# A change to a kernel

A Trainium2 kernel in Tile. Each change is traced through the code before it is run; then its result is given, and at the end why.

## The inputs

From the reference program:

~~~python
D_MODEL = 1024
BATCH = 1
SEQ = 256
DEPTH = 1
ATT_HEADS = 8
ATT_HEAD_DIM = D_MODEL // ATT_HEADS
ATT_WIDTH = ATT_HEADS * ATT_HEAD_DIM
MOBA_BLOCK = 256
MOBA_TOPK = 3
Q_CHUNK = 16
REL_BUCKETS = 32
REL_MAX_DIST = 128
ML_HEADS = 4
ML_HEAD_DIM = D_MODEL // ML_HEADS
ML_WIDTH = ML_HEADS * ML_HEAD_DIM
ML_CHUNK = 64
CONV_WIDTH = 4
EPS = 1e-6
NEG_INF = -1e30
SPLIT = [ATT_WIDTH] * 4 + [ML_WIDTH] * 5 + [ML_HEADS, ML_HEADS] + [D_MODEL, D_MODEL]
D_IN = sum(SPLIT)
SPLIT_IDX = tuple(int(i) for i in np.cumsum(SPLIT)[:-1])
kernel_name = 'moba_mlstm_gated_hybrid'
_drawn_inputs = setup_inputs
def setup_inputs(seed: int = 0) -> dict:
    key = jax.random.key(seed)
    ks = jax.random.split(key, 18)
    f32 = jnp.float32
    def nrm(k, shape, s):
        return jax.random.normal(k, shape, f32) * s
    D = D_MODEL
    return {
        'x': nrm(ks[0], (BATCH, SEQ, D), 1.0),
        'c': nrm(ks[1], (BATCH, D), 1.0),
        'w_ada': nrm(ks[2], (DEPTH, D, 3 * D), 0.5 * D ** -0.5),
        'b_ada': nrm(ks[3], (DEPTH, 3 * D), 0.02),
        'norm_w': 1.0 + nrm(ks[4], (DEPTH, D), 0.02),
        'w_in': nrm(ks[5], (DEPTH, D, D_IN), D ** -0.5),
        'q_norm_w': 1.0 + nrm(ks[6], (DEPTH, ATT_HEAD_DIM), 0.02),
        'k_norm_w': 1.0 + nrm(ks[7], (DEPTH, ATT_HEAD_DIM), 0.02),
        'rel_bias': nrm(ks[8], (REL_BUCKETS, ATT_HEADS), 0.5),
        'conv_w': nrm(ks[9], (DEPTH, CONV_WIDTH, 2 * ML_WIDTH), CONV_WIDTH ** -0.5),
        'conv_b': nrm(ks[10], (DEPTH, 2 * ML_WIDTH), 0.02),
        'b_igate': nrm(ks[11], (DEPTH, ML_HEADS), 0.1),
        'b_fgate': jnp.linspace(3.0, 6.0, ML_HEADS, dtype=f32)[None, :] + nrm(ks[12], (DEPTH, ML_HEADS), 0.1),
        'ml_norm_w': 1.0 + nrm(ks[13], (DEPTH, ML_WIDTH), 0.02),
        'w_att_proj': nrm(ks[14], (DEPTH, ATT_WIDTH, D), ATT_WIDTH ** -0.5),
        'w_ml_proj': nrm(ks[15], (DEPTH, ML_WIDTH, D), ML_WIDTH ** -0.5),
        'w_out': nrm(ks[16], (DEPTH, D, D), D ** -0.5),
    }
def setup_inputs(seed=0):
    import zlib
    import numpy as np
    out = dict(_drawn_inputs(seed))
    spreads = {}
    factors = {'b_ada': 3.751,
     'norm_w': 8.0,
     'q_norm_w': 8.0,
     'k_norm_w': 8.0,
     'rel_bias': 2.821,
     'conv_b': 8.0,
     'b_igate': 8.0,
     'ml_norm_w': 8.0}
    for name, (base, spread) in spreads.items():
        noise = np.random.default_rng([zlib.crc32(name.encode()), seed]).standard_normal(out[name].shape)
        drawn = base * np.exp(spread * noise) if base else spread * noise
        out[name] = __import__('jax').numpy.asarray(drawn.astype(out[name].dtype))
    for name, factor in factors.items():
        out[name] = (out[name] * factor).astype(out[name].dtype)
    return out
~~~

## The kernel

This version passes the check below. Parts that the changes do not touch are left out, as marked.

~~~python
import math
from contextlib import ExitStack
import concourse.bass as bass
import concourse.tile as tile
from concourse import mybir
from concourse._compat import with_exitstack
from concourse.masks import make_identity
F32 = mybir.dt.float32
F32R = mybir.dt.float32r
AF = mybir.ActivationFunctionType
OP = mybir.AluOpType
AX = mybir.AxisListType
D = 1024
S = 256
KT = 8
AH, AD = 8, 128
MH, MD = 4, 256
EPS = 1e-6
NEG = -1e30
BUCKETS = 32
RING, WS_AT = 1152, 80
COL = dict(qa=0, ka=1024, va=2048, za=3072, qm=4096, km=5120, vm=6144, zm=7168, om=8192,
           ig=9216, fg=9220, ga=9224, gm=10248)
D_IN = 11272
P_NW, P_SH, P_SC, P_GT, NPRM = 0, 8, 16, 24, 32
# ... lines 26 to 31 left out
WARM = 1
KX = 248
NR = 1536 + KX + 8
def rel_bucket_starts():
    first, ratio = BUCKETS // 2, math.log(128 / (BUCKETS // 2))
    out = []
    for dist in range(S):
        if dist < first:
            out.append(dist)
        else:
            out.append(min(first + int(math.log(dist / first) / ratio * (BUCKETS - first) + 1e-9),
                           BUCKETS - 1))
    return out
@with_exitstack
def tile_hybrid(ctx: ExitStack, tc: tile.TileContext, x, c, params, params2, rel_t, w_row, ada_mod, ada_gate,
                w_in, w_att_proj, w_ml_proj, w_out, out):
    nc = tc.nc
    PS = bass.MemoryType.PSUM
# ... lines 50 to 55 left out
    consts = ctx.enter_context(tc.tile_pool(name="consts", bufs=1))
    rawp = ctx.enter_context(tc.tile_pool(name="rawp", bufs=6))
    dram = ctx.enter_context(tc.tile_pool(name="dram", bufs=1, space=bass.MemoryType.DRAM))
    ctx.enter_context(tc.manual_schedule())
    ident = consts.tile([128, 128], F32, name="ident")
    ones = consts.tile([128, 128], F32, name="ones")
    prm = consts.tile([128, NPRM], F32, name="prm")
    prm2 = consts.tile([128, NPRM2], F32, name="prm2")
    relT = consts.tile([AH, BUCKETS], F32, name="relT")
    rvec = consts.tile([AH, 384], F32, name="rvec")
    hTh = consts.tile([128, KT, S], F32R, name="hTh")
    hTl = consts.tile([128, KT, S], F32R, name="hTl")
    Ab = consts.tile([128, KT], F32, name="Ab")
    Bb = consts.tile([128, KT], F32, name="Bb")
    b1 = consts.tile([128, KT], F32, name="b1")
    mhalf = consts.tile([128, 16], F32, name="mhalf")
    qns = consts.tile([128, 1], F32, name="qns")
    ssx = consts.tile([128, 2], F32, name="ssx")
    rsx = consts.tile([128, 2], F32, name="rsx")
    rvd = dram.tile([32, AH, 384], F32, name="rvd")
    bgt = prm2[:36, P_G:P_G + 1]
    p1 = ExitStack()
    ph = p1.enter_context(tc.tile_pool(name="ph1", bufs=1, reuse_waits="tile"))
    pp = p1.enter_context(tc.tile_pool(name="ps1", bufs=1, space=PS))
    xt = ph.tile([128, 2, D], F32, name="xt")
    xnT = ph.tile([128, KT, S], F32, name="xnT")
# ... lines 82 to 91 left out
    adat, wrow, wsp, hf = {}, {}, {}, {}
    def load_ada(k):
        t = ph.tile([128, 2, D], F32, name="adat", bufs=4)
        for s in (1, 0):
            nc.sync.dma_start(t[:, s], ada_mod[k, s])
        adat[k] = t
    def load_row(k):
        t = rawp.tile([128, 2048], F32, name="raw")
        for c0, c1 in ((0, 512), (512, NR)) if k < 4 else ((0, NR),):
            nc.sync.dma_start(t[:, c0:c1], w_row[k, :, c0:c1])
        wrow[k] = t
    def modulation(k):
        kc = slice(k, k + 1)
        for s, m, b, r in ((1, prm[:, P_NW + k:P_NW + k + 1], b1[:, kc], Ab), (0, 1.0, prm[:, P_SH + k:P_SH + k + 1], Bb)):
            nc.vector.tensor_tensor_reduce(sq[:, 1], adat[k][:, s], cb, m, b, OP.mult, OP.add, r[:, kc])
    sums = {}
    def modulation_sum(k, s):
        if s:
            sums[k] = ph.tile([128, 2], F32, name="sums", bufs=2)
        nc.vector.tensor_tensor_reduce(sq[:, 1], adat[k][:, s], cb, 1.0, 0.0, OP.mult, OP.add, sums[k][:, s:s + 1])
    def modulation_scale(k):
        kc = slice(k, k + 1)
        nc.scalar.activation(Ab[:, kc], sums[k][:, 1:2], AF.Identity, scale=prm[:, P_NW + k:P_NW + k + 1], bias=b1[:, kc])
    def modulation_shift(k):
        kc = slice(k, k + 1)
        nc.scalar.activation(Bb[:, kc], sums[k][:, 0:1], AF.Identity, bias=prm[:, P_SH + k:P_SH + k + 1])
    def modulate(k, parts="ij"):
        kc = slice(k, k + 1)
        if "i" in parts:
            nc.scalar.activation(hTh[:, k], xnT[:, k], AF.Identity, scale=Ab[:, kc], bias=Bb[:, kc])
        if "j" not in parts:
            return
        hf[k] = ph.tile([128, S], F32, name="hf", bufs=2)
        nc.scalar.activation(hf[k], xnT[:, k], AF.Identity, scale=Ab[:, kc], bias=Bb[:, kc])
    def modulate_low(k):
        nc.vector.tensor_tensor(hTl[:, k], hf[k], hTh[:, k].bitcast(F32), op=OP.subtract)
    def split_hi(k, c0, c1, copy=nc.scalar.copy):
        if k not in wsp:
            wsp[k] = (ph.tile([128, NR], F32R, name="wrh", bufs=3), ph.tile([128, NR], F32R, name="wrl", bufs=3))
        copy(wsp[k][0][:, c0:c1], wrow[k][:, c0:c1])
    def split_low(k, e, c0, c1):
        h, l = wsp[k]
        cs = slice(c0, c1)
        e.tensor_tensor(l[:, cs], wrow[k][:, cs], h[:, cs].bitcast(F32), op=OP.subtract)
    def mm_row(k, ch, passes=(0, 1, 2)):
        h, l = wsp[k]
        n = 512 if ch < 3 else NR - 1536
        cs = slice(ch * 512, ch * 512 + n)
        ops = ((hTh, h), (hTl, h), (hTh, l)) if ch else ((hTh, h), (hTh, l), (hTl, h))
        for i in passes:
            a, b = ops[i]
            for t in range(2):
                nc.tensor.matmul(pm[ch][:, t], a[:, k, t * 128:(t + 1) * 128], b[:, cs],
                                 start=k == 0 and i == 0 and (ch < 3 or t == 0),
                                 stop=k == KT - 1 and i == 2 and (ch < 3 or t == 1), skip_group_check=ch == 3)
    lp = [0]
    def next_loads(n):
        while n and lp[0] < len(P1_LOADS):
            (load_ada if P1_LOADS[lp[0]][0] == "A" else load_row)(int(P1_LOADS[lp[0]][1]))
            lp[0] += 1
            n -= 1
    next_loads(4)
    diag = ph.tile([128, 2, 128], F32, name="diag")
    sq = ph.tile([128, 2, D], F32, name="sq")
    cb = ph.tile([128, D], F32, name="cb")
    pp.tile([128, 512], F32, name="aux1")
    pp.tile([128, 1024], F32, name="pm1")
    pp.tile([128, 512], F32, name="pg")
    pw = pp.tile([128, 2, 512], F32, name="warm", tag="pm0")
    def keep_clock(n):
        for _ in range(n):
            nc.tensor.matmul(pw[:, 0, 0:128], ident, ident, start=True, stop=True)
    keep_clock(WARM)
    pc = [pp.tile([128, 512], F32, name="pc0", tag="pg"), pp.tile([128, D], F32, name="pc1", tag="pm2")]
    for n in range(2):
        nc.tensor.matmul(pc[n][:, 0:512], ones[0:1, :], crow[:, n * 512:(n + 1) * 512], start=True, stop=True)
    def root(t):
        nc.gpsimd.tensor_tensor(rsx[:, t:t + 1], ssx[:, t:t + 1], mhalf[:, 0:1], op=OP.pow)
    nc.vector.tensor_tensor_reduce(sq[:, 0], xt[:, 0], xt[:, 0], 1.0 / D, EPS, OP.mult, OP.add, ssx[:, 0:1])
    root(0)
    nc.scalar.activation(sq[:, 1], xt[:, 1], AF.Square, scale=1.0 / 32, accum_out=ssx[:, 1:2])
    nc.gpsimd.tensor_scalar(ssx[:, 1:2], ssx[:, 1:2], EPS, None, op0=OP.add)
    root(1)
    for n in range(2):
        nc.vector.tensor_copy(cb[:, n * 512:(n + 1) * 512], pc[n][:, 0:512])
    nc.vector.scalar_tensor_tensor(b1, prm[:, P_SC:P_SC + 8], 1.0, prm[:, P_NW:P_NW + 8], op0=OP.add, op1=OP.mult)
    for t in range(2):
        nc.scalar.activation(diag[:, t], ident, AF.Copy, scale=rsx[:, t:t + 1])
    xps = {}
    def x_transposes(kp):
        pa = pp.tile([128, 2, 256], F32, name="xps", tag=("pm1", "aux1", "pg", "aux1")[kp])
        for t in range(2):
            for kk in range(2):
                k = 2 * kp + kk
                o, v = pa[:, kk, t * 128:(t + 1) * 128], xt[:, t, k * 128:(k + 1) * 128]
                nc.tensor.matmul(o, v, diag[:, t], start=t == 0 and kk == 0, stop=t == 1 and kk == 1,
                                 skip_group_check=True)
        xps[kp] = pa
    def x_copy(kp):
        nc.scalar.copy(xnT[:, 2 * kp:2 * kp + 2, :], xps[kp])
    pm = [None, None, None, None]
    def open_banks(last):
        if last:
            pm[3] = pp.tile([128, 2, NR - 1536], F32, name="pg")
        for i in () if last else (0, 1, 2):
            pm[i] = pp.tile([128, 2, 512], F32, name=f"pm{i}", tag=f"pm{i}")
    def some(*what):
        return lambda k: [mm_row(k, ch, (i,)) for ch, i in what]
    def rel_prep(part):
        bk = rel_bucket_starts()
        for b in range(8 * part, 8 * part + 8):
            ds_ = [d for d in range(S) if bk[d] == b]
            m0, m1 = 255 - max(ds_), 255 - min(ds_) + 1
            nc.gpsimd.tensor_copy(rvec[:, m0:m1], relT[:, b:b + 1].to_broadcast([AH, m1 - m0]))
    def late_params():
        nc.sync.dma_start(prm2, params2)
    def q_scale():
        nc.vector.tensor_scalar(qns, prm2[:, P_QN:P_QN + 1], AD ** -0.5, None, op0=OP.mult)
    def rel_write():
        nc.sync.dma_start(rvd.rearrange("b h m -> h b m"), rvec[:, None, :].to_broadcast([AH, 32, 384]))
    for step in P1_STEPS:
        op, k = step[0], int(step[1])
        if op == "L":
            next_loads(k)
        else:
            dict(C=modulation, H=modulate, R=rel_prep, K=keep_clock, T=x_transposes, t=x_copy, B=open_banks,
                 w=lambda k: split_hi(k, 0, 512), x=lambda k: split_hi(k, 512, 1024), y=lambda k: split_hi(k, 1024, NR),
                 U=lambda k: split_low(k, nc.vector, 0, 512), z=lambda k: split_low(k, nc.vector, 512, 1024),
# ... lines 220 to 222 left out
                 P=lambda k: mm_row(k, 0), Q=lambda k: mm_row(k, 1, (0, 1)), q=lambda k: mm_row(k, 1, (2,)),
                 N=lambda k: mm_row(k, 2), M=lambda k: mm_row(k, 3),
                 n=some((2, 0), (2, 1), (3, 0), (3, 1)), m=some((2, 2), (3, 2)),
                 e=some((0, 0), (0, 1), (0, 2), (1, 0), (1, 1), (1, 2), (2, 0), (2, 1), (3, 0), (3, 1), (2, 2), (3, 2))
                 )[op](k)
    chunks = []
    def seg(kind, src, c0, name, stat=None):
        for hf in range(2):
            chunks.append(dict(kind=kind, src=src, c0=c0, half=hf, n=512, name=name, stat=stat))
    chunks.append(dict(kind="tok", src=win, c0=COL["ka"] + KX, half=1, n=512 - KX, name="ka", stat=None))
    seg("tok", win, COL["va"], "va")
    seg("ws", win, COL["za"], "za")
    seg("ws", win, COL["qm"], "qm")
    seg("ws", win, COL["km"], "km")
    seg("ws", watt, 0, "att", "ya")
    seg("tok", win, COL["zm"], "zm")
    seg("tok", win, COL["vm"], "vm")
    seg("tok", win, COL["om"], "om")
    seg("ws", win, COL["ga"], "ga")
    seg("ws", win, COL["gm"], "gm")
    seg("ws", wml, 0, "ml", "ym")
    seg("tok", wout, 0, "out", "y")
    NCH = len(chunks)
    NG = 4 * NCH
    C = {}
    for i, ch in enumerate(chunks):
        C[ch["name"], ch["half"]] = i
    def done(name, half):
        return 4 * (C[name, half] + 1)
    loads = []
    raw_of = {}
    last_use = {}
    def add_load(fn):
        loads.append(fn)
        return len(loads) - 1
    def raw_tile():
        return rawp.tile([128, 2048], F32, name="raw")
    rawt = {}
    def mk_single(c0, n, q):
        def f():
            t = raw_tile()
            v = t.rearrange("p (k n) -> p k n", k=4)
            nc.sync.dma_start(v[:, :, 0:n], win[:, 4 * q:4 * q + 4, c0:c0 + n])
            return v
        return f
    def mk_pair(src, c0, kp):
        def f():
            t = raw_tile()
            v = t.rearrange("p (k n) -> p k n", k=2)
            nc.sync.dma_start(v, src[:, 2 * kp:2 * kp + 2, c0:c0 + 1024])
            return v
        return f
    NSINGLE = 3
    GSEG = ("att", "zm", "vm", "om")
    gate_loads = []
    for i, ch in enumerate(chunks):
        if i < NSINGLE:
            for q in range(2):
                li = add_load(mk_single(ch["c0"] + 512 * ch["half"], ch["n"], q))
                for g in (2 * q, 2 * q + 1):
                    raw_of[4 * i + g] = (li, slice(2 * (g % 2), 2 * (g % 2) + 2), slice(0, ch["n"]))
                last_use[li] = 4 * i + 2 * q + 1
        elif ch["half"] == 0:
            if ch["name"] in GSEG:
                gate_loads.append(add_load(mk_pair(ada_gate, 0, len(gate_loads))))
            for kp in range(4):
                li = add_load(mk_pair(ch["src"], ch["c0"], kp))
                for hf in range(2):
                    raw_of[4 * (i + hf) + kp] = (li, slice(0, 2), slice(hf * 512, hf * 512 + 512))
                last_use[li] = 4 * (i + 1) + kp
    xload = add_load(lambda: None)
    issued = [0]
    def issue(n):
        while issued[0] < min(n, len(loads) - 1):
            rawt[issued[0]] = loads[issued[0]]()
            issued[0] += 1
    issue(2)
# ... lines 300 to 304 left out
    hl = ctx.enter_context(tc.tile_pool(name="hl", bufs=1, reuse_waits="tile"))
    ps = ctx.enter_context(tc.tile_pool(name="ps", bufs=1, space=PS, reuse_waits="tile"))
    SL = {}
    FREE = {'s2': 112, 's1': 96, 's4': 48}
    def free(tag):
        if tag in FREE:
            hl.tile([128, FREE.pop(tag)], F32, name="free_" + tag, bufs=1)
    def slot(tag, shape, dt, name):
        free(tag)
        return hl.tile(shape, dt, name=name, tag=tag, bufs=1)
    def aux(shape):
        return ps.tile(shape, F32, name="aux", bufs=4)
    whl = {}
    HB = 5
    pool_lo = set()
    for nm in ("qm", "km"):
        for hf in range(2):
            pool_lo.update((done(nm, hf) + 3, done(nm, hf) + 4))
    def split(g, between=()):
        li, ks, cs = raw_of[g]
        w = rawt[li][:, ks, cs]
        n = chunks[g // 4]["n"]
        at0 = WS_AT if chunks[g // 4]["kind"] == "ws" else 0
        h = hl.tile([128, RING], F32R, name="wh", bufs=HB)[:, at0:at0 + 1024].rearrange("p (k n) -> p k n", k=2)[:, :, 0:n]
        l = hl.tile([128, RING], F32R, name="wl", bufs=HB)[:, at0:at0 + 1024].rearrange("p (k n) -> p k n", k=2)[:, :, 0:n]
        nc.scalar.copy(h, w)
        for fn, a in between:
            fn(*a)
        e = nc.gpsimd if g in pool_lo else nc.vector
        e.tensor_tensor(l, w, h.bitcast(F32), op=OP.subtract)
        whl[g] = (h, l)
    hooks, hooks_between = {}, {}
    def at(step, fn, *a):
        hooks.setdefault(step, []).append((fn, a))
    def between(step, fn, *a):
        hooks_between.setdefault(step, []).append((fn, a))
    T = {}
    def qk_evac(ps_t, which, half, c0=0, n=512):
        if which + "t" not in T:
            T[which + "t"] = slot("s0" if which == "q" else "s1", [128, 2, 2, 512], F32, which + "t")
            T[which + "T"] = slot("s2" if which == "q" else "s3", [128, AH, S], F32, which + "T")
        nc.scalar.copy(T[which + "t"][:, half, :, c0:c0 + n], ps_t[:, :, 0:n])
    def qk_ms(which, half):
        sqt = hl.tile([128, 2, 512], F32, name="sqt", tag="scr", bufs=2)
        nc.scalar.activation(sqt, T[which + "t"][:, half], AF.Square)
        ms = hl.tile([128, 8], F32, name="ms", bufs=4)
        nc.vector.tensor_reduce(ms, sqt.rearrange("p t (h d) -> p (t h) d", d=AD), axis=AX.X, op=OP.add)
        nc.gpsimd.tensor_scalar(ms, ms, 1.0 / AD, EPS, op0=OP.mult, op1=OP.add)
        nc.gpsimd.tensor_tensor(ms, ms, mhalf[:, 0:8], op=OP.pow)
        T["ms", which, half] = ms
    def qk_norm(which, half):
        v = T[which + "t"][:, half].rearrange("p t (h d) -> p (t h) d", d=AD)
        nc.vector.tensor_tensor(v, v, T["ms", which, half].unsqueeze(2).to_broadcast([128, 8, AD]), op=OP.mult)
    def qk_T(which, half):
        tok, dst = T[which + "t"], T[which + "T"]
        sc = qns if which == "q" else prm2[:, P_KN:P_KN + 1]
        for h0 in (4 * half, 4 * half + 2):
            pa = aux([128, 2, 256])
            for hh in range(2):
                for t in range(2):
                    nc.tensor.transpose(pa[:, hh, t * 128:(t + 1) * 128],
                                        tok[:, half, t, (h0 % 4 + hh) * 128:(h0 % 4 + hh + 1) * 128], ident)
            nc.scalar.activation(dst[:, h0:h0 + 2, :], pa, AF.Copy, scale=sc)
    def bias_read():
        L = 384
        Tb = slot("bias", [128, AH, S], F32, "Tb")
        for a in range(4):
            src = bass.AP(tensor=rvd.tensor, offset=rvd.offset + 127 - 32 * a,
                          ap=[[AH * L - 1, 32], [L, AH], [1, S]])
            nc.sync.dma_start(Tb[32 * a:32 * a + 32], src)
        T["Tb"] = Tb
    f = slice(32, 36)
    def gates_evac():
        gt = hl.tile([128, 2, 2, 32], F32, name="gt")
        nc.gpsimd.memset(gt, 0.0)
        nc.scalar.copy(gt[:, :, :, 0:4], pm[3][:, :, KX:KX + 8].rearrange("p t (g h) -> p t g h", g=2))
        T["gt"] = gt.rearrange("p t g h -> p t (g h)")
    def gates_0():
        G = slot("s6", [36, 8, S], F32, "G")
        T["G"] = G
        pa = aux([36, S])
        for t in range(2):
            nc.tensor.transpose(pa[:, t * 128:(t + 1) * 128], T["gt"][:, t, 0:36], ident)
        nc.scalar.activation(G[f, 0], pa[f], AF.Identity, bias=bgt[f])
        nc.scalar.activation(G[0:4, 0], pa[0:4], AF.Identity, bias=bgt[0:4])
    def gates_1():
        G = T["G"]
        nc.scalar.activation(G[f, 1], G[f, 0], AF.Abs)
        nc.scalar.activation(G[f, 1], G[f, 1], AF.Exp, scale=-1.0)
        nc.gpsimd.memset(G[0:4, 2], 0.0)
        nc.gpsimd.tensor_scalar(G[f, 2], G[f, 1], 1.0, None, op0=OP.add)
        nc.gpsimd.tensor_scalar(G[f, 4], G[f, 2], -1.0, None, op0=OP.add)
        nc.gpsimd.tensor_tensor(G[f, 4], G[f, 4], G[f, 1], op=OP.subtract)
        nc.gpsimd.tensor_scalar(G[f, 5], G[f, 0], 0.0, None, op0=OP.min)
    def gates_2():
        G = T["G"]
        nc.scalar.activation(G[f, 3], G[f, 2], AF.Ln)
    def gates_3():
        G = T["G"]
        nc.vector.reciprocal(G[f, 2], G[f, 2])
        nc.gpsimd.tensor_tensor(G[f, 4], G[f, 4], G[f, 2], op=OP.mult)
        nc.gpsimd.tensor_tensor(G[f, 3], G[f, 3], G[f, 4], op=OP.subtract)
        nc.gpsimd.tensor_tensor(G[f, 5], G[f, 5], G[f, 3], op=OP.subtract)
    def gates_copy():
        G = T["G"]
        nc.scalar.copy(G[0:4, 1], G[f, 5])
    def gates_4():
        G = T["G"]
        nc.vector.tensor_tensor_scan(G[0:4, 3], G[0:4, 1], G[0:4, 2], 0.0, op0=OP.add, op1=OP.add)
        GE = hl.tile([36, S], F32, name="GE")
        T["GE"] = GE
        nc.gpsimd.memset(GE, 0.0)
        nc.vector.tensor_tensor(GE[0:4], G[0:4, 0], G[0:4, 3], op=OP.subtract)
        nc.vector.tensor_tensor_scan(G[0:4, 4], GE[0:4], GE[0:4], 0.0, op0=OP.max, op1=OP.max)
    def gates_5():
        G = T["G"]
        nc.vector.tensor_scalar(G[0:4, 5], G[0:4, 4], -1.0, None, op0=OP.mult)
        nc.vector.tensor_tensor(G[0:4, 6], G[0:4, 3], G[0:4, 4], op=OP.add)
        nc.scalar.activation(T["GE"][32:36], G[0:4, 6], AF.Exp, scale=-1.0)
        T["md"] = dram.tile([4, S], F32, name="md")
        nc.sync.dma_start(T["md"], G[0:4, 5])
    def gates_6():
        NM = hl.tile([128, MH, 384], F32, name="NM")
        T["NM"] = NM
        md = T["md"]
        nc.sync.dma_start(NM[:, :, 0:S], bass.AP(tensor=md.tensor, offset=md.offset,
                                                 ap=[[0, 128], [S, MH], [1, S]]))
    def gates_7():
        NM = T["NM"]
        nc.gpsimd.tensor_copy(NM[:, :, 256:384], NM[:, :, 128:256])
        for c0 in (0, 256):
            nc.gpsimd.affine_select(NM[:, :, c0:c0 + 128], NM[:, :, c0:c0 + 128], pattern=[[0, MH], [1, 128]],
                                    compare_op=OP.is_ge, fill=NEG, base=0, channel_multiplier=-1)
    def gates_T():
        pa = aux([128, 2, 64])
        for t in range(2):
            nc.tensor.transpose(pa[:, t, 0:36], T["GE"][:, t * 128:(t + 1) * 128], ident[:36, :36])
        gc = hl.tile([128, 2, 36], F32, name="gc")
        nc.vector.tensor_copy(gc, pa[:, :, 0:36])
        T["gc"] = gc
    def gates_D():
        DT = T["NM"]
        for h in range(MH):
            nc.scalar.activation(DT[:, h, 0:256], DT[:, h, 0:256], AF.Exp, bias=T["gc"][:, 0, h:h + 1])
            nc.scalar.activation(DT[:, h, 256:384], DT[:, h, 256:384], AF.Exp, bias=T["gc"][:, 1, h:h + 1])
    def att_qk(h):
# ... lines 451 to 456 left out
        P = hl.tile([128, 384], F32, name="P", bufs=3)
        st = hl.tile([128, 4], F32, name="st", bufs=3)
# ... lines 459 to 463 left out
    def att_exp(h):
        P, st = T["P", h]
        nc.scalar.activation(P[:, 0:256], P[:, 0:256], AF.Exp, scale=-1.0, bias=st[:, 0:1], accum_out=st[:, 2:3])
        nc.scalar.activation(P[:, 256:384], P[:, 256:384], AF.Exp, scale=-1.0, bias=st[:, 1:2],
                             accum_out=st[:, 3:4])
    def att_norm(h):
        P, st = T["P", h]
        nc.vector.reciprocal(st[:, 2:4], st[:, 2:4])
        nc.vector.tensor_scalar(P[:, 0:256], P[:, 0:256], st[:, 2:3], None, op0=OP.mult)
        nc.vector.tensor_scalar(P[:, 256:384], P[:, 256:384], st[:, 3:4], None, op0=OP.mult)
    def att_PT(h):
        P = T["P", h][0]
        pa = aux([128, 384])
        nc.tensor.transpose(pa[:, 0:128], P[:, 256:384], ident)
        nc.tensor.transpose(pa[:, 128:256], P[:, 0:128], ident)
        nc.tensor.transpose(pa[:, 256:384], P[:, 128:256], ident)
        nc.scalar.copy(T["PT"][:, h], pa)
    def att_av(h0):
# ... lines 482 to 485 left out
        pa = aux([128, 2, 256])
# ... lines 487 to 492 left out
        yf = hl.tile([128, 2, 256], F32, name="yf", tag="scr", bufs=2)
        hs = slice(h0, h0 + 2)
# ... lines 495 to 497 left out
    def ev_va(pt, half):
        if half == 0:
            T["va"] = slot("s4", [128, 2, D], F32, "vat")
        nc.scalar.copy(T["va"][:, :, half * 512:half * 512 + 512], pt)
    def ev_za(pt, half):
        if half == 0:
            T["za"] = slot("s0", [128, AH, S], F32, "zat")
        nc.scalar.activation(T["za"][:, 4 * half:4 * half + 4], pt, AF.Silu)
    def conv(pt, half, nm, q):
        if nm not in T:
            T[nm] = slot("s3" if nm == "qm" else "s0", [128, KT, S], F32, nm + "T")
        base = (0 if nm == "qm" else 8) + 4 * half
        ii = (2 * q, 2 * q + 1)
        def col(r):
            return prm2[:, r:r + 1]
# ... lines 513 to 515 left out
        for j in (2, 1, 0):
            sh = 3 - j
            for i in ii:
                d = T[nm][:, 4 * half + i, sh:]
                nc.vector.scalar_tensor_tensor(d, pt[:, i, :S - sh], col(P_CW + 16 * j + base + i), d,
                                               op0=OP.mult, op1=OP.add)
    def conv_silu(half, nm, q):
        d = T[nm][:, 4 * half + 2 * q:4 * half + 2 * q + 2]
        nc.scalar.activation(d, d, AF.Silu)
    def ev_att(pt, half):
        if half == 0:
            T["att"] = slot("s4", [128, KT, S], F32, "attT")
        nc.scalar.copy(T["att"][:, 4 * half:4 * half + 4], pt)
    def ev_zm(pt, half):
        if half == 0:
            T["zm"] = slot("s1", [128, 2, D], F32, "zmt")
        nc.scalar.activation(T["zm"][:, :, half * 512:half * 512 + 512], pt, AF.Silu)
    def ev_vm(pt, half):
        if half == 0:
            T["vm"] = slot("s0", [128, 2, MH, MD + 2], F32R, "vaug")
            T["vml"] = slot("s6", [128, 2, MH, MD], F32R, "vml")
            nc.gpsimd.tensor_copy(T["vm"][:, :, :, MD:MD + 2],
                                  ones[:, 0:16].rearrange("p (t h n) -> p t h n", t=2, h=MH))
        v, hs = pt.rearrange("p t (h d) -> p t h d", d=MD), slice(2 * half, 2 * half + 2)
        nc.scalar.copy(T["vm"][:, :, hs, 0:MD], v)
        nc.vector.tensor_tensor(T["vml"][:, :, hs], v, T["vm"][:, :, hs, 0:MD].bitcast(F32), op=OP.subtract)
    def ev_om(pt, half):
        if half == 0:
            T["om"] = slot("s2", [128, 2, D], F32, "omt")
        nc.scalar.activation(T["om"][:, :, half * 512:half * 512 + 512], pt, AF.Sigmoid)
    def ev_ga(pt, half):
        if half == 0:
            T["ga"] = slot("s5", [128, KT, S], F32, "gat")
        v = T["ga"][:, 4 * half:4 * half + 4]
        nc.scalar.activation(v, pt, AF.Sigmoid)
        nc.gpsimd.tensor_tensor(v, v, T["att"][:, 4 * half:4 * half + 4], op=OP.mult)
    def ev_gm(pt, half):
        if half == 0:
            T["gm"] = slot("s1", [128, KT, S], F32, "gmt")
        nc.scalar.activation(T["gm"][:, 4 * half:4 * half + 4], pt, AF.Sigmoid)
    def ev_ml(pt, half):
        if half == 0:
            T["yh"], T["yl"] = hTh, hTl
        for q in range(2):
            ks = slice(4 * half + 2 * q, 4 * half + 2 * q + 2)
            yf = hl.tile([128, 2, 256], F32, name="yf", tag="scr", bufs=2)
            nc.vector.tensor_tensor(yf, pt[:, 2 * q:2 * q + 2], T["gm"][:, ks], op=OP.mult)
            nc.vector.tensor_tensor(yf, yf, T["ga"][:, ks], op=OP.add)
            nc.scalar.copy(T["yh"][:, ks], yf)
            nc.vector.tensor_tensor(T["yl"][:, ks], yf, T["yh"][:, ks].bitcast(F32), op=OP.subtract)
    def ml_scores(h):
        qm, km = T["qm"], T["km"]
        pa = aux([128, 384])
# ... lines 569 to 575 left out
        if "SDh" not in T:
            SD = slot("s5", [128, 2, MH, 384], F32R, "SD")
# ... lines 578 to 580 left out
    def ml_num(h):
        SDh, SDl, vm, vml, so = T["SDh"], T["SDl"], T["vm"], T["vml"], T["om"]
        if "den" not in T:
            T["den"] = hl.tile([128, 2, MH], F32, name="den")
            T["ssq"] = hl.tile([128, 2, MH], F32, name="ssq")
        for t in range(2):
# ... lines 587 to 595 left out
            sqm = hl.tile([128, MD], F32, name="sqm", bufs=2)
            nc.scalar.activation(sqm, u, AF.Square, accum_out=T["ssq"][:, t, h:h + 1])
    def ml_y(hp):
        hs = slice(2 * hp, 2 * hp + 2)
        so, sz = T["om"], T["zm"]
        em = T["gc"][:, :, 32 + 2 * hp:34 + 2 * hp]
        r = hl.tile([128, 2, 2], F32, name="r", bufs=2)
        f = hl.tile([128, 2, 2], F32, name="f", bufs=2)
# ... lines 604 to 610 left out
        for t in range(2):
            for hh in range(2):
                h = 2 * hp + hh
                u = so[:, t, h * MD:(h + 1) * MD]
                nc.vector.scalar_tensor_tensor(u, u, f[:, t, hh:hh + 1], sz[:, t, h * MD:(h + 1) * MD],
                                               op0=OP.mult, op1=OP.mult)
    def ml_T(kp):
        if kp == 0:
            T["ymh"] = slot("s0", [128, KT, S], F32R, "ymh")
            T["yml"] = slot("s3", [128, KT, S], F32R, "yml")
        pa = aux([128, 2, 256])
        for kk in range(2):
            for t in range(2):
                k = 2 * kp + kk
                nc.tensor.transpose(pa[:, kk, t * 128:(t + 1) * 128], T["om"][:, t, k * 128:(k + 1) * 128], ident)
        for kk in range(2):
            k = 2 * kp + kk
            wcol = prm2[:, P_ML + k:P_ML + k + 1]
            nc.scalar.activation(T["ymh"][:, k], pa[:, kk], AF.Copy, scale=wcol)
            nc.vector.scalar_tensor_tensor(T["yml"][:, k], pa[:, kk], wcol, T["ymh"][:, k].bitcast(F32),
                                           op0=OP.mult, op1=OP.subtract)
    def gate_init():
        T["cb"] = slot("bias", [128, D], F32, "cbg")
        T["gcol"] = hl.tile([128, KT], F32, name="gcol")
        nc.scalar.dma_start(T["cb"], bass.AP(tensor=c.tensor, offset=c.offset, ap=[[0, 128], [1, D]]))
    def gate_acc(j):
        w = rawt[gate_loads[j // 2]][:, j % 2]
        nc.vector.tensor_tensor_reduce(w, w, T["cb"], 1.0, prm[:, P_GT + j:P_GT + j + 1], OP.mult, OP.add,
                                       T["gcol"][:, j:j + 1])
    def gate_write():
        T["gd"] = dram.tile([KT, 128], F32, name="gd")
        nc.sync.dma_start(T["gd"].rearrange("k p -> p k"), T["gcol"])
    def gate_read():
        gd = T["gd"]
        T["gateb"] = slot("s4", [128, D], F32, "gateb")
        nc.sync.dma_start(T["gateb"], bass.AP(tensor=gd.tensor, offset=gd.offset, ap=[[0, 128], [1, D]]))
    def load_x():
        t = raw_tile()
        T["x"] = t.rearrange("p (t d) -> p t d", t=2)
        nc.sync.dma_start(T["x"], x2)
    def ev_out(pt, c0, n, t):
        cs = slice(c0, c0 + n)
        o = hl.tile([128, n], F32, name="o", tag="scr", bufs=2)
        nc.vector.tensor_tensor(o, pt, T["gateb"][:, cs], op=OP.mult)
        nc.vector.tensor_tensor(o, o, T["x"][:, t, cs], op=OP.add)
        nc.sync.dma_start(o2[:, t, cs], o)
    EV = dict(va=ev_va, za=ev_za, att=ev_att,
              zm=ev_zm, vm=ev_vm, om=ev_om, ga=ev_ga, gm=ev_gm, ml=ev_ml)
    at(0, q_scale)
    at(0, qk_evac, pm[2], "k", 0)
# ... lines 661 to 679 left out
    for step, fn in ((5, gates_1), (8, gates_2), (10, gates_3), (12, gates_copy), (13, gates_4), (15, gates_5),
                     (17, gates_6), (17, gates_T), (18, gates_7), (21, gates_D)):
        at(step, fn)
    for nm in ("qm", "km"):
        for hf in range(2):
            s = done(nm, hf)
            for q in range(2):
                at(s + q, lambda i, *a: conv(mmt[i], *a), C[nm, hf], hf, nm, q)
                at(s + q + 1, conv_silu, hf, nm, q)
    for q in range(2):
        at(done("za", 0) + 1 + q, att_av, 2 * q)
        at(done("za", 1) + 1 + q, att_av, 4 + 2 * q)
    s = done("km", 0)
    at(s + 3, ml_scores, 0)
    at(s + 4, ml_scores, 1)
    s = done("km", 1)
    at(s + 3, ml_scores, 2)
    at(s + 4, ml_scores, 3)
    at(4 * C["att", 0] - 10, gate_init)
    gate_left = {}
    for q, nm in enumerate(GSEG):
        s = 4 * C[nm, 0] - 4
        at(s, gate_acc, 2 * q)
        at(s + 1, gate_acc, 2 * q + 1)
        gate_left[s + 1] = gate_loads[q]
    at(4 * C["ga", 0], gate_write)
    at(4 * C["gm", 0] + 4, gate_read)
    for hp in range(2):
        s = done("om", hp)
        at(s + 1, ml_num, 2 * hp)
        at(s + 2, ml_num, 2 * hp + 1)
        at(s + 3, ml_y, hp)
        at(s + 7, ml_T, 2 * hp)
        at(s + 8, ml_T, 2 * hp + 1)
    A = HB - 1
    cons = {}
    for li, g in last_use.items():
        cons.setdefault(g, []).append(li)
    consumed = set()
    mmt = {}
    def pump():
        n = 0
        while n in consumed:
            n += 1
        issue(n + 6)
    ps.tile([128, 512], F32, name="aux", bufs=4)
    early = {1: [(qk_evac, (pm[0], "q", 0))], 3: [(qk_evac, (pm[1], "q", 1)), (qk_ms, ("q", 0))]}
    stat = dict(ya=("yah", "yal"), ym=("ymh", "yml"), y=("yh", "yl"))
    for g in range(A):
        split(g)
        for fn, a in early.get(g, []):
            fn(*a)
        consumed.update(li for li in cons.get(g, []) if li not in gate_loads)
    pump()
    for g in range(NG):
        ci, kp = divmod(g, 4)
        ch = chunks[ci]
        if g + A < NG:
            split(g + A, hooks_between.get(g, []))
            consumed.update(li for li in cons.get(g + A, []) if li not in gate_loads)
        if kp == 0:
            if ci > 0:
                pc = chunks[ci - 1]
                if pc["name"] == "ka":
                    qk_evac(mmt[ci - 1], "k", 1, KX, 512 - KX)
                    qk_ms("k", 1)
                elif pc["name"] in EV:
                    EV[pc["name"]](mmt[ci - 1], pc["half"])
                elif pc["name"] == "out":
                    for t in range(2):
                        ev_out(mmt[ci - 1][:, t], pc["half"] * 512, 512, t)
            sh = [128, 2, 512] if ch["kind"] == "tok" else [128, 4, 256]
            if ci < NCH - 1:
                mmt[ci] = ps.tile(sh, F32, name="mm", bufs=2)
        for fn, a in hooks.get(g, []):
            fn(*a)
        if g in gate_left:
            consumed.add(gate_left[g])
        pump()
        if g == NG - 8:
            load_x()
        sh_, sl_ = (hTh, hTl) if ch["stat"] is None else (T[stat[ch["stat"]][0]], T[stat[ch["stat"]][1]])
        wh, wl = whl[g]
        if ci == NCH - 1:
            continue
        for kk in range(2):
            k = 2 * kp + kk
            first, last = k == 0, k == KT - 1
            if ch["kind"] == "tok":
                for t in range(2):
                    a, b = sh_[:, k, t * 128:(t + 1) * 128], sl_[:, k, t * 128:(t + 1) * 128]
                    o = mmt[ci][:, t, 0:ch["n"]]
                    nc.tensor.matmul(o, a, wh[:, kk], start=first, stop=False)
                    nc.tensor.matmul(o, a, wl[:, kk], start=False, stop=False)
                    nc.tensor.matmul(o, b, wh[:, kk], start=False, stop=last)
            else:
                for i in range(4):
                    cs = slice(i * 128, (i + 1) * 128)
                    o = mmt[ci][:, i]
                    nc.tensor.matmul(o, wh[:, kk, cs], sh_[:, k], start=first and i % 2 == 0, stop=False,
                                     skip_group_check=True)
                    nc.tensor.matmul(o, wh[:, kk, cs], sl_[:, k], start=False, stop=False, skip_group_check=True)
                    nc.tensor.matmul(o, wl[:, kk, cs], sh_[:, k], start=False, stop=last and i % 2 == 1,
                                     skip_group_check=True)
    ci = NCH - 1
    for t, c0, n in ((0, 0, 512), (1, 0, 256), (1, 256, 256)):
        pt = ps.tile([128, n], F32, name="mm", bufs=2)
        for k in range(KT):
            wh, wl = whl[4 * ci + k // 2]
            wh, wl = wh[:, k % 2, c0:c0 + n], wl[:, k % 2, c0:c0 + n]
            a, b = T["yh"][:, k, t * 128:(t + 1) * 128], T["yl"][:, k, t * 128:(t + 1) * 128]
            nc.tensor.matmul(pt, a, wh, start=k == 0, stop=False)
            nc.tensor.matmul(pt, a, wl, start=False, stop=False)
            nc.tensor.matmul(pt, b, wh, start=False, stop=k == KT - 1)
        ev_out(pt, 512 + c0, n, t)
_OUTS = [((1, 256, 1024), 'float32')]
def _lay_out(x, c, w_ada, b_ada, norm_w, w_in, q_norm_w, k_norm_w, rel_bias, conv_w, conv_b, b_igate, b_fgate,
             ml_norm_w, w_att_proj, w_ml_proj, w_out):
    import numpy as np
    params = np.zeros((128, NPRM), x.dtype)
    params2 = np.zeros((128, NPRM2), x.dtype)
    for p, col, a in ((params, P_NW, norm_w), (params, P_SH, b_ada), (params2, P_CB, conv_b),
                      (params2, P_ML, ml_norm_w), (params2, P_QN, q_norm_w), (params2, P_KN, k_norm_w),
                      (params2, P_CW, conv_w)):
        a = a.reshape(-1, 128).T
        p[:, col:col + a.shape[1]] = a
    params2[0:4, P_G] = b_igate[0]
    params2[32:36, P_G] = b_fgate[0]
    w_row = np.concatenate([w_in[0, :, :1536 + KX], w_in[0, :, COL["ig"]:COL["ig"] + 8]], axis=1).reshape(KT, 128, NR)
    ada_mod = w_ada[0, :, :2 * D].reshape(D, 2, KT, 128).transpose(2, 1, 3, 0)
    ada_gate = w_ada[0, :, 2 * D:].reshape(D, KT, 128).transpose(2, 1, 0)
    return dict(x=x, c=c.reshape(1, D), params=params, params2=params2, rel_t=rel_bias.T, w_row=w_row, ada_mod=ada_mod, ada_gate=ada_gate,
                w_in=w_in, w_att_proj=w_att_proj, w_ml_proj=w_ml_proj, w_out=w_out)
def kernel(**inputs):
    import numpy as _np
    import concourse.bacc as _bacc
    import concourse.tile as _tile
    from concourse import mybir as _mybir
    from concourse.bass_utils import run_bass_kernel_spmd as _run
    nc = _bacc.Bacc("TRN2", target_bir_lowering=False, num_devices=1)
    arrays, args = {}, []
    for name, a in _lay_out(**{k: _np.asarray(v) for k, v in inputs.items()}).items():
        a = _np.ascontiguousarray(a)
        arrays[f"in_{name}_dram"] = a
        args.append(nc.dram_tensor(f"in_{name}_dram", a.shape, _mybir.dt.from_np(a.dtype), kind="ExternalInput").ap())
    for i, (shape, dtype) in enumerate(_OUTS):
        dt = _mybir.dt.from_np(_np.dtype(dtype))
        args.append(nc.dram_tensor(f"out_{i}_dram", shape, dt, kind="ExternalOutput").ap())
    with _tile.TileContext(nc) as tc:
        tile_hybrid(tc, *args)
    r = _run(nc, [arrays], core_ids=[0])
    return r.results[0]["out_0_dram"]
~~~

## The check

Each version is built for the chip and then run in the instruction-level simulator with its race detector on. The run must end, and the outputs must be finite and agree with the reference within bounds. A version can fail by a data race, a semaphore race, a deadlock, NaN or inf, wrong values, a read of memory that it has not written, or a refusal by the build. The simulator fills memory that was never written with NaN and refuses most reads of bytes that still belong to an earlier tile. Tile gives a tile its slot at its first write; tiles of one tag take their slots in the order in which the code first writes them, while other ready work may be reordered; a deadlock over slots is found when the kernel is built.

## Change 1, to the kernel above

~~~diff
--- before.py
+++ after.py
@@ -226,7 +226,11 @@
                  e=some((0, 0), (0, 1), (0, 2), (1, 0), (1, 1), (1, 2), (2, 0), (2, 1), (3, 0), (3, 1), (2, 2), (3, 2))
                  )[op](k)
     chunks = []
+    STRASSEN = ('zm', 'vm', 'om')
     def seg(kind, src, c0, name, stat=None):
+        if name in STRASSEN:
+            chunks.append(dict(kind="str", src=src, c0=c0, half=0, n=512, name=name, stat=stat))
+            return
         for hf in range(2):
             chunks.append(dict(kind=kind, src=src, c0=c0, half=hf, n=512, name=name, stat=stat))
     chunks.append(dict(kind="tok", src=win, c0=COL["ka"] + KX, half=1, n=512 - KX, name="ka", stat=None))
@@ -243,12 +247,18 @@
     seg("ws", wml, 0, "ml", "ym")
     seg("tok", wout, 0, "out", "y")
     NCH = len(chunks)
-    NG = 4 * NCH
-    C = {}
+    C, step0, owner = {}, [], []
     for i, ch in enumerate(chunks):
         C[ch["name"], ch["half"]] = i
+        step0.append(len(owner))
+        owner.extend([i] * (14 if ch["kind"] == "str" else 4))
+    NG = len(owner)
+    for nm in STRASSEN:
+        C[nm, 1] = C[nm, 0]
+    def start(name, half=0):
+        return step0[C[name, half]]
     def done(name, half):
-        return 4 * (C[name, half] + 1)
+        return step0[C[name, half]] + (14 if name in STRASSEN else 4)
     loads = []
     raw_of = {}
     last_use = {}
@@ -272,24 +282,35 @@
             nc.sync.dma_start(v, src[:, 2 * kp:2 * kp + 2, c0:c0 + 1024])
             return v
         return f
+    def mk_quarter(src, c0, r, h):
+        def f():
+            v = raw_tile().rearrange("p (k n) -> p k n", k=4)
+            nc.sync.dma_start(v, src[:, 4 * r:4 * r + 4, c0 + 512 * h:c0 + 512 * h + 512])
+            return v
+        return f
     NSINGLE = 3
-    GSEG = ("att", "zm", "vm", "om")
+    GSEG = ("gm", "gm", "ml", "ml")
     gate_loads = []
+    blocks = {}
     for i, ch in enumerate(chunks):
         if i < NSINGLE:
             for q in range(2):
                 li = add_load(mk_single(ch["c0"] + 512 * ch["half"], ch["n"], q))
                 for g in (2 * q, 2 * q + 1):
-                    raw_of[4 * i + g] = (li, slice(2 * (g % 2), 2 * (g % 2) + 2), slice(0, ch["n"]))
-                last_use[li] = 4 * i + 2 * q + 1
+                    raw_of[step0[i] + g] = (li, slice(2 * (g % 2), 2 * (g % 2) + 2), slice(0, ch["n"]))
+                last_use[li] = step0[i] + 2 * q + 1
+        elif ch["kind"] == "str":
+            for r, h, last in ((0, 0, 7), (0, 1, 3), (1, 1, 13), (1, 0, 11)):
+                blocks[ch["name"], r, h] = li = add_load(mk_quarter(ch["src"], ch["c0"], r, h))
+                last_use[li] = step0[i] + last
         elif ch["half"] == 0:
-            if ch["name"] in GSEG:
+            for _ in range(GSEG.count(ch["name"])):
                 gate_loads.append(add_load(mk_pair(ada_gate, 0, len(gate_loads))))
             for kp in range(4):
                 li = add_load(mk_pair(ch["src"], ch["c0"], kp))
                 for hf in range(2):
-                    raw_of[4 * (i + hf) + kp] = (li, slice(0, 2), slice(hf * 512, hf * 512 + 512))
-                last_use[li] = 4 * (i + 1) + kp
+                    raw_of[step0[i + hf] + kp] = (li, slice(0, 2), slice(hf * 512, hf * 512 + 512))
+                last_use[li] = step0[i + 1] + kp
     xload = add_load(lambda: None)
     issued = [0]
     def issue(n):
@@ -321,10 +342,15 @@
         for hf in range(2):
             pool_lo.update((done(nm, hf) + 3, done(nm, hf) + 4))
     def split(g, between=()):
-        li, ks, cs = raw_of[g]
-        w = rawt[li][:, ks, cs]
-        n = chunks[g // 4]["n"]
-        at0 = WS_AT if chunks[g // 4]["kind"] == "ws" else 0
+        ch = chunks[owner[g]]
+        if ch["kind"] == "str":
+            j = g - step0[owner[g]]
+            w = form(ch["name"], j // 2)[:, 2 * (j % 2):2 * (j % 2) + 2]
+        else:
+            li, ks, cs = raw_of[g]
+            w = rawt[li][:, ks, cs]
+        n = ch["n"]
+        at0 = WS_AT if ch["kind"] == "ws" else 0
         h = hl.tile([128, RING], F32R, name="wh", bufs=HB)[:, at0:at0 + 1024].rearrange("p (k n) -> p k n", k=2)[:, :, 0:n]
         l = hl.tile([128, RING], F32R, name="wl", bufs=HB)[:, at0:at0 + 1024].rearrange("p (k n) -> p k n", k=2)[:, :, 0:n]
         nc.scalar.copy(h, w)
@@ -339,6 +365,83 @@
     def between(step, fn, *a):
         hooks_between.setdefault(step, []).append((fn, a))
     T = {}
+    def block(name, r, h):
+        return rawt[blocks[name, r, h]]
+    def form(name, p):
+        if p == 4:
+            return T["t1", name]
+        return block(name, *((0, 0), (0, 1), (1, 0), (0, 0), None, (1, 0), (1, 1))[p])
+    def sum_forms(name, which, u):
+        us = slice(2 * u, 2 * u + 2)
+        if which == 1 and u == 0:
+            T["t1", name] = slot("bias", [128, 4, 512], F32, "t1")
+        o, a, b = {1: (None, (0, 0), (0, 1)), 3: ((0, 1), (0, 1), (1, 1)), 2: ((0, 0), None, (1, 1)),
+                   4: ((1, 0), (0, 0), (1, 0))}[which]
+        o, a, b = ((T["t1", name] if i is None else block(name, *i))[:, us] for i in (o, a, b))
+        nc.gpsimd.tensor_tensor(o, a, b, op=OP.add)
+    def left_sums():
+        Sh = hl.tile([128, 64 + 4 * 512], F32R, name="Sh")[:, 64:].rearrange("p (s k m) -> p s k m", s=4, k=4)
+        Sl = hl.tile([128, 4 * 512], F32R, name="Sl").rearrange("p (s k m) -> p s k m", s=4, k=4)
+        r = slot("bias", [128, 4, 4, 128], F32, "lsum")
+        q = [(slice(4 * (i % 2), 4 * (i % 2) + 4), slice(128 * (i // 2), 128 * (i // 2) + 128)) for i in range(4)]
+        for i in range(4):
+            nc.gpsimd.tensor_tensor(r[:, i], hTh[:, q[i][0], q[i][1]].bitcast(F32), hTl[:, q[i][0], q[i][1]].bitcast(F32),
+                                    op=OP.add)
+        nc.gpsimd.tensor_tensor(r[:, 3], r[:, 2], r[:, 3], op=OP.subtract)
+        nc.gpsimd.tensor_tensor(r[:, 2], r[:, 0], r[:, 2], op=OP.subtract)
+        nc.gpsimd.tensor_tensor(r[:, 0], r[:, 3], r[:, 0], op=OP.subtract)
+        nc.gpsimd.tensor_tensor(r[:, 1], r[:, 1], r[:, 0], op=OP.add)
+        T["Sh"], T["Sl"], T["lsum"] = Sh, Sl, r
+    def left_split(i):
+        nc.scalar.copy(T["Sh"][:, i], T["lsum"][:, i])
+        nc.gpsimd.tensor_tensor(T["Sl"][:, i], T["lsum"][:, i], T["Sh"][:, i].bitcast(F32), op=OP.subtract)
+    def left(p, k):
+        i = (None, 2, None, 0, 3, None, 1)[p]
+        if i is not None:
+            return T["Sh"][:, i, k], T["Sl"][:, i, k]
+        k, t = ((k, 0), None, (4 + k, 0), None, None, (4 + k, 1))[p]
+        return hTh[:, k, t * 128:(t + 1) * 128], hTl[:, k, t * 128:(t + 1) * 128]
+    def str_evac(ci, p):
+        ch, (ba, bb) = chunks[ci], mmt[ci]
+        put = PIECE[ch["name"]]
+        if p == 0:
+            T["pa"] = hl.tile([128, 2, 512], F32, name="pa", tag="scr", bufs=2)
+            nc.scalar.copy(T["pa"][:, 0], ba[:, 0])
+        elif p == 1:
+            nc.vector.tensor_tensor(T["pa"][:, 1], ba[:, 1], T["pa"][:, 0], op=OP.add)
+        elif p == 2:
+            put(ba[:, 0], 0, 0)
+        elif p == 3:
+            T["pu"] = hl.tile([128, 2, 512], F32, name="pu", tag="scr", bufs=2)
+            for i in (1, 0):
+                nc.vector.tensor_tensor(T["pu"][:, i], bb[:, 1], T["pa"][:, i], op=OP.add)
+        elif p == 4:
+            nc.vector.tensor_tensor(T["pu"][:, 1], bb[:, 0], T["pu"][:, 1], op=OP.subtract)
+            put(T["pu"][:, 1], 1, 1)
+        elif p == 5:
+            nc.vector.tensor_tensor(T["pa"][:, 0], ba[:, 1], T["pu"][:, 0], op=OP.add)
+            put(T["pa"][:, 0], 1, 0)
+        else:
+            nc.vector.tensor_tensor(T["pu"][:, 0], bb[:, 0], T["pu"][:, 0], op=OP.subtract)
+            put(T["pu"][:, 0], 0, 1)
+    def put_zm(v, t, h):
+        if "zm" not in T:
+            T["zm"] = slot("s1", [128, 2, D], F32, "zmt")
+        nc.scalar.activation(T["zm"][:, t, h * 512:h * 512 + 512], v, AF.Silu)
+    def put_om(v, t, h):
+        if "om" not in T:
+            T["om"] = slot("s2", [128, 2, D], F32, "omt")
+        nc.scalar.activation(T["om"][:, t, h * 512:h * 512 + 512], v, AF.Sigmoid)
+    def put_vm(v, t, h):
+        if "vm" not in T:
+            T["vm"] = slot("s0", [128, 2, MH, MD + 2], F32R, "vaug")
+            T["vml"] = slot("s6", [128, 2, MH, MD], F32R, "vml")
+            nc.gpsimd.tensor_copy(T["vm"][:, :, :, MD:MD + 2],
+                                  ones[:, 0:16].rearrange("p (t h n) -> p t h n", t=2, h=MH))
+        v, hs = v.rearrange("p (h d) -> p h d", d=MD), slice(2 * h, 2 * h + 2)
+        nc.scalar.copy(T["vm"][:, t, hs, 0:MD], v)
+        nc.vector.tensor_tensor(T["vml"][:, t, hs], v, T["vm"][:, t, hs, 0:MD].bitcast(F32), op=OP.subtract)
+    PIECE = dict(zm=put_zm, om=put_om, vm=put_vm)
     def qk_evac(ps_t, which, half, c0=0, n=512):
         if which + "t" not in T:
             T[which + "t"] = slot("s0" if which == "q" else "s1", [128, 2, 2, 512], F32, which + "t")
@@ -695,17 +798,24 @@
     s = done("km", 1)
     at(s + 3, ml_scores, 2)
     at(s + 4, ml_scores, 3)
-    at(4 * C["att", 0] - 10, gate_init)
+    at(start("ga"), gate_init)
     gate_left = {}
     for q, nm in enumerate(GSEG):
-        s = 4 * C[nm, 0] - 4
+        s = start(nm) - 4 + 2 * (q % 2)
         at(s, gate_acc, 2 * q)
         at(s + 1, gate_acc, 2 * q + 1)
         gate_left[s + 1] = gate_loads[q]
-    at(4 * C["ga", 0], gate_write)
-    at(4 * C["gm", 0] + 4, gate_read)
+    at(start("ml"), gate_write)
+    at(start("ml") + 2, gate_read)
+    at(start("qm"), left_sums)
+    for i, j in enumerate((2, 0, 3, 1)):
+        at(start("qm") + 1 + i, left_split, j)
+    for nm in STRASSEN:
+        s = start(nm)
+        for w, u, g in ((1, 0, -7), (1, 1, -6), (3, 0, -5), (3, 1, -5), (2, 0, -4), (2, 1, -3), (4, 0, 0), (4, 1, 1)):
+            at(s + g, sum_forms, nm, w, u)
     for hp in range(2):
-        s = done("om", hp)
+        s = done("om", hp) + (4 * hp if "om" in STRASSEN else 0)
         at(s + 1, ml_num, 2 * hp)
         at(s + 2, ml_num, 2 * hp + 1)
         at(s + 3, ml_y, hp)
@@ -732,8 +842,11 @@
         consumed.update(li for li in cons.get(g, []) if li not in gate_loads)
     pump()
     for g in range(NG):
-        ci, kp = divmod(g, 4)
+        ci = owner[g]
+        kp = g - step0[ci]
         ch = chunks[ci]
+        if ch["kind"] == "str" and kp and kp % 2 == 0:
+            str_evac(ci, kp // 2 - 1)
         if g + A < NG:
             split(g + A, hooks_between.get(g, []))
             consumed.update(li for li in cons.get(g + A, []) if li not in gate_loads)
@@ -743,13 +856,17 @@
                 if pc["name"] == "ka":
                     qk_evac(mmt[ci - 1], "k", 1, KX, 512 - KX)
                     qk_ms("k", 1)
+                elif pc["kind"] == "str":
+                    str_evac(ci - 1, 6)
                 elif pc["name"] in EV:
                     EV[pc["name"]](mmt[ci - 1], pc["half"])
                 elif pc["name"] == "out":
                     for t in range(2):
                         ev_out(mmt[ci - 1][:, t], pc["half"] * 512, 512, t)
-            sh = [128, 2, 512] if ch["kind"] == "tok" else [128, 4, 256]
-            if ci < NCH - 1:
+            sh = [128, 4, 256] if ch["kind"] == "ws" else [128, 2, 512]
+            if ch["kind"] == "str":
+                mmt[ci] = [ps.tile(sh, F32, name="mm", bufs=2) for _ in range(2)]
+            elif ci < NCH - 1:
                 mmt[ci] = ps.tile(sh, F32, name="mm", bufs=2)
         for fn, a in hooks.get(g, []):
             fn(*a)
@@ -761,6 +878,16 @@
         sh_, sl_ = (hTh, hTl) if ch["stat"] is None else (T[stat[ch["stat"]][0]], T[stat[ch["stat"]][1]])
         wh, wl = whl[g]
         if ci == NCH - 1:
+            continue
+        if ch["kind"] == "str":
+            p, ba, bb = kp // 2, *mmt[ci]
+            o = (ba[:, 0], ba[:, 1], ba[:, 0], bb[:, 1], bb[:, 0], ba[:, 1], bb[:, 0])[p]
+            for kk in range(2):
+                k = 2 * (kp % 2) + kk
+                a, b = left(p, k)
+                nc.tensor.matmul(o, a, wh[:, kk], start=k == 0 and p in (0, 1, 3, 4), stop=False, skip_group_check=True)
+                nc.tensor.matmul(o, a, wl[:, kk], start=False, stop=False, skip_group_check=True)
+                nc.tensor.matmul(o, b, wh[:, kk], start=False, stop=k == 3, skip_group_check=True)
             continue
         for kk in range(2):
             k = 2 * kp + kk
@@ -785,7 +912,7 @@
     for t, c0, n in ((0, 0, 512), (1, 0, 256), (1, 256, 256)):
         pt = ps.tile([128, n], F32, name="mm", bufs=2)
         for k in range(KT):
-            wh, wl = whl[4 * ci + k // 2]
+            wh, wl = whl[step0[ci] + k // 2]
             wh, wl = wh[:, k % 2, c0:c0 + n], wl[:, k % 2, c0:c0 + n]
             a, b = T["yh"][:, k, t * 128:(t + 1) * 128], T["yl"][:, k, t * 128:(t + 1) * 128]
             nc.tensor.matmul(pt, a, wh, start=k == 0, stop=False)
@@ -816,7 +943,7 @@
     import concourse.tile as _tile
     from concourse import mybir as _mybir
     from concourse.bass_utils import run_bass_kernel_spmd as _run
-    nc = _bacc.Bacc("TRN2", target_bir_lowering=False, num_devices=1)
+    nc = _bacc.Bacc("TRN2", target_bir_lowering=False, num_devices=1, dynamic_dma_scratch_size=2048)
     arrays, args = {}, []
     for name, a in _lay_out(**{k: _np.asarray(v) for k, v in inputs.items()}).items():
         a = _np.ascontiguousarray(a)
~~~

### Trace

1. Hunks in order.
- `seg`: `zm`, `vm`, `om` become one chunk each, of kind "str".
- `step0`, `owner`: a "str" chunk has 14 steps, the others 4; `done` and `start` follow.
- Loads: `mk_quarter` fills `raw` tiles; gate loads move to gm and ml; new `last_use` values.
- `split`: weights come from `form`.
- New helpers: `t1` and `lsum` in tag "bias"; `Sh`, `Sl` in `hl`; `pa`, `pu` in tag "scr"; `put_*` write s1, s2, s0, s6.
- Hooks: gates, left sums and `sum_forms` are placed; the second head pair after `om` gets `4 * hp`.
- Main loop: `str_evac`, two "mm" tiles per str chunk, seven products.
- `whl` uses `step0`; the DMA scratch becomes 2048.

2. Steps by hand: ka 0-3, va 4-11, za 12-19, qm 20-27, km 28-35, att 36-43, zm 44-57, vm 58-71, om 72-85, ga 86-93, gm 94-101, ml 102-109, out 110-117. NG = 118.

3. Is the algebra right? `left_sums` leaves r3 = A21-A22, r2 = A11-A21, r0 = A21-A22-A11, r1 = A12+A21-A22-A11. `sum_forms` gives t1 = B11+B12, (0,1) = B12+B22, (0,0) = B11+B12+B22, (1,0) = the sum of all four.
 The products are P0 = A11·B11, P1 = (A11-A21)(B12+B22), P2 = A12·B21, P3 = r0·(B11+B12+B22), P4 = r3·t1, P5 = A22·(sum of four), P6 = r1·B22.
 P0+P2 is C11. P4-P3-P0-P1 reduces to A21B12+A22B22. P0+P1+P3+P5 reduces to A21B11+A22B21. P4+P6-P3-P0 reduces to A11B12+A12B22. These match the `put` targets (0,0), (1,1), (1,0), (0,1).

4. Are the blocks overwritten too early? For zm, s = 44. At g = 40, `split(44)` copies (0,0) first and the hook then overwrites its first half; g = 41 does the second half. (0,1) is overwritten at 39, after t1 read it at 37 and 38, and is split at 42 and 43. (1,0) is split at 44 and 45, each before its overwrite hook. t1 is split at 48 and 49. The order in the text is right, and Tile tracks the overlaps.

5. PSUM. `ba` and `bb` are [128,2,512] fp32, two banks each; with four "aux" banks that makes eight. P0 starts `ba[:,0]` and P2 adds to it with `start=False`; P1/P5 and P4/P6 do the same in `ba[:,1]` and `bb[:,0]`; P3 is alone in `bb[:,1]`. The Trainium skill's page on PSUM says `first_mm` clears the whole bank on the quadrants written and that the last flag has no effect. No other start falls in those banks between the paired products, so the sums hold. Each vector op takes one PSUM input.

6. Are raw tiles issued in time? Load numbers: att 18-21, zm 22-25, vm 26-29, om 30-33, ga 34-37, gates 38-39, gm 40-43, gates 44-45, ml 46-49, out 50-53.
 At g = 36, load 18 is consumed, n = 19 and `issue(25)` has made 22-24 before the hook at 37. At 47, n = 24 and loads reach 29, before 51. At 53, n = 26 and loads reach 31, before 65; at 61 they reach 33. Gates 38 and 39 exist from 81 and are used at 90-93. Gate 44 exists from 91 and 45 from 93, used at 98-101. `load_x` at 110 comes after load 53 was issued. No missing key and no early reuse among these.

7. Tag "bias": `lsum` 20-24, t1 of zm 37-49, of vm 51-63, of om 65-77, `cbg` 86-101. Each interval ends before the next begins. Tb's last reader is in `att_qk`, whose hooks are partly left out; that handover cannot be closed here.

8. Space in bytes, from the printed tiles. Constants are about 19840 and rawp is 49152. In `hl`: slots s0-s6 and bias 69696, wh and wl 46080, scr 8192, and about 16100 for NM, P, sqm, GE, gt, gc, the free tiles and small ones. That is about 209056. `Sh` 8448 and `Sl` 8192 give 225696, against 229376-2048 = 227328. About 1.6 KB is left. The growth of 16640 is offset by 14336 of scratch; left-out allocations could narrow the margin, but no overflow is shown. No printed DMA is issued from gpsimd.

9. Operands and names. `Sh` is written by `scalar.copy` as F32R and `Sl` by gpsimd in SBUF; splits 21-24 precede the first use at 46. `pa` and `pu` are two scr tiles; `pa` is last read in p = 5 and `pu` in p = 6, before the next chunk's versions. No other printed scr user runs in steps 44-86.

10. Slots after `om`. With `s = done("om", hp) + (4 * hp ...)`, s = 86 and 90. `ml_num` runs at 87, 88, 91, 92; `ml_y` at 89, 93; `ml_T` at 93, 94, 97, 98. Tag s0: vaug is last read at 92 and `ymh` comes at 93, in order. Tag s1: zmt is last read at 93 and gmt comes at 98. Tag s4: att is last read in `ev_ga` at 94 and gateb comes at 104.

11. Tag s5: does its next tile come after SD's last read? `SD = slot("s5", [128, 2, MH, 384], F32R, "SD")`, and `ml_num` takes `T["SDh"], T["SDl"]`. The next s5 tile is `T["ga"] = slot("s5", [128, KT, S], F32, "gat")` in `ev_ga` for half 0, called at kp = 0 of ga half 1, which is g = 90. `ml_num(2)` and `ml_num(3)` are traced at 91 and 92. Before the change they came 1 and 2 steps into ga, while `ev_ga` came at step 4 of ga; the added 4 moves them to 5 and 6.

12. Can that inversion resolve? Tag s5 has `bufs=1`. The first write of `gat`, an ACT sigmoid at 90, needs SD released, and SD's release depends on all accessors, including those traced at 91 and 92. `tc.manual_schedule()` holds the traced order, so the slot is asked for before the instructions that free it have been placed: the slot deadlock that the build finds. A scheduler free to run `ml_num` first would get through, since `ml_num(2)` does not need `gat` and the weight ring is four steps ahead. How far manual scheduling allows that is not printed.

13. Weighing: algebra, weight staging, PSUM and loads hold. The tight space and Tb's handover are open but show no fault. The s5 inversion is fixed by step numbers in printed lines and would be met at build time. The forecast is a deadlock over the s5 slot, with a pass possible if ready work may overtake the `gat` write.

Verdict before the run: it deadlocks (chance of passing: 30 in 100).

### Result

The version passed the check.

## Why change 1 passed

A near version deadlocked:

~~~text
DeadlockException: Deadlock detected!
Tile t1_1972 (needed by I-1973, InstTensorTensor from kernel.py::381) is waiting for a slot of tag 'bias' of pool 'hl' (bufs=1); all of that tag's slots are held by lsum_1922.
Tile raw_2244 (needed by I-2245, InstDMACopy from kernel.py::288) is waiting for a slot of tag 'raw' (without tag= or offset=, a tile's tag is its name) of pool 'rawp' (bufs=6); all of that tag's slots are held by raw_1702, raw_1732, raw_1931, raw_1974, raw_2008, raw_2050.
If the tiles on a line above must be live at the same time, raise bufs= for their tag or give some of them another tag.
  line 955, in kernel: with _tile.TileContext(nc) as tc:
~~~

From that version to this one:

~~~diff
--- before.py
+++ after.py
@@ -808,7 +808,7 @@
     at(start("ml"), gate_write)
     at(start("ml") + 2, gate_read)
-    at(start("att"), left_sums)
+    at(start("qm"), left_sums)
     for i, j in enumerate((2, 0, 3, 1)):
-        at(start("att") + 1 + i, left_split, j)
+        at(start("qm") + 1 + i, left_split, j)
     for nm in STRASSEN:
         s = start(nm)
~~~

The easiest place to break is tag "bias" of pool `hl`, bufs=1, shared by `lsum` and `t1`. `at(start("qm"), left_sums)` writes `lsum` at step 20, and the splits read it at 21 to 24. `sum_forms(1, 0)` for zm first writes `t1` at 44 - 7 = 37, long after the last reader.

In the near version `left_sums` runs at `start("att")` = 36 and the splits at 37 to 40. The split for j = 2 comes before `t1` at 37; those for j = 0, 3 and 1 come at 38 to 40. `t1` is written by `nc.gpsimd.tensor_tensor(o, a, b, op=OP.add)`, and each later split reads `lsum` with another `nc.gpsimd.tensor_tensor`, behind it on the same engine. The message names that wait: `t1_1972` on `lsum_1922`. The `raw_2244` line is likely a consequence, since the blocked sums and later splits keep raw tiles in use.

The deciding rule comes from code and message together: with one slot, the next tile's first write must not stand ahead of the old tile's readers in a queue those readers need. The s5 inversion escapes it, likely because `gat` is written on ACT while SD's readers in `ml_num` are TensorE matmuls (those lines are left out).

On a chip. No chip run of this version is shown, and a pass in the simulator leaves that open.

The trace in hindsight. Step 12 went wrong. "`tc.manual_schedule()` holds the traced order, so the slot is asked for before the instructions that free it" took trace order as one order across all engines. Each engine has its own queue. The `gat` sigmoid at 90 holds up ACT and what waits on ACT's later output, such as the gpsimd multiply in `ev_ga`, but not the TensorE work up to 92. The weight splits for steps 90 to 92 were traced at 86 to 88, and the split for 94 also precedes `ev_ga`, so TensorE is not fed by anything behind `gat`. The four "aux" banks were likely last filled by `ml_num(0)` and `ml_num(1)` at 87 and 88, before the blocked write (the lines of `ml_num` that take them are left out). Step 11's step numbers are right, but the waits behind `gat` were not followed engine by engine. Step 12 saw that `ml_num(2)` does not need `gat` and that the weight ring is four steps ahead, but credited this only to a scheduler free to reorder. Step 13 repeated the error when it said that the inversion would be met at build time.

Step 7 gave the correct `lsum` and `t1` intervals, but closed them as one line among several, without noting that their writers and the last reader of `lsum` share gpsimd. The passing version does not have the fault claimed at s5.

To carry over. When a change moves a tile into a bufs=1 tag, compare the old tile's last reader with the new tile's first write; where they are inverted, ask whether that reader sits behind the blocked write on its own engine or depends on work that does.
